# A change to a kernel

A Trainium2 kernel in Tile for eight cores. Each change is traced through the code before it is run; then its result is given, and at the end why.

## The inputs

From the reference program:

~~~python
D_MODEL = 1024
BATCH = 1
SEQ = 1024
DEPTH = 1
HEAD_DIM = 64
N_HEADS_DIL = 8
N_HEADS_FOX = 8
D_DIL = N_HEADS_DIL * HEAD_DIM
D_FOX = N_HEADS_FOX * HEAD_DIM
D_MIX = D_DIL + D_FOX
D_IN = 3 * D_DIL + 3 * D_FOX + N_HEADS_FOX
DILATED_BRANCHES = ((128, 1), (512, 4), (2048, 16))
SEG = 128
BLOCK_Q = 128
N_BUCKETS = 32
MAX_DISTANCE = 2048
N_GROUPS = 4
EXPERTS_PER_GROUP = 8
N_EXPERTS = N_GROUPS * EXPERTS_PER_GROUP
TOP_K_IN_GROUP = 2
D_EXPERT = 256
EPS = 1e-6
SCALE = HEAD_DIM ** -0.5
NEG_INF = -1e30
kernel_name = "hymba_dilated_fox_hmoe_layer"
_drawn_inputs = setup_float32
def setup_float32(seed: int = 0) -> dict:
    key = jax.random.key(0)
    ks = jax.random.split(key, 20)
    f32 = jnp.float32
    nrm = lambda k, shape, s: jax.random.normal(k, shape, f32) * s
    return {
        "x": nrm(ks[0], (BATCH, SEQ, D_MODEL), 1.0),
        "w_in": nrm(ks[1], (DEPTH, D_MODEL, D_IN), D_MODEL ** -0.5),
        "b_forget": 2.0 + nrm(ks[2], (DEPTH, N_HEADS_FOX), 0.5),
        "attn_norm": 1.0 + nrm(ks[3], (DEPTH, D_MODEL), 0.02),
        "out_norm_dil": 1.0 + nrm(ks[4], (DEPTH, D_DIL), 0.02),
        "out_norm_fox": 1.0 + nrm(ks[5], (DEPTH, D_FOX), 0.02),
        "w_out": nrm(ks[6], (DEPTH, D_MIX, D_MODEL), D_MIX ** -0.5),
        "ffn_norm": 1.0 + nrm(ks[7], (DEPTH, D_MODEL), 0.02),
        "w_router_group": nrm(ks[8], (DEPTH, D_MODEL, N_GROUPS), D_MODEL ** -0.5),
        "b_router_group": nrm(ks[9], (DEPTH, N_GROUPS), 0.01),
        "w_router_expert": nrm(ks[10], (DEPTH, D_MODEL, N_EXPERTS), D_MODEL ** -0.5),
        "b_router_expert": nrm(ks[11], (DEPTH, N_EXPERTS), 0.01),
        "w_expert_gate": nrm(ks[12], (DEPTH, N_EXPERTS, D_MODEL, D_EXPERT), D_MODEL ** -0.5),
        "w_expert_up": nrm(ks[13], (DEPTH, N_EXPERTS, D_MODEL, D_EXPERT), D_MODEL ** -0.5),
        "w_expert_down": nrm(ks[14], (DEPTH, N_EXPERTS, D_EXPERT, D_MODEL), D_EXPERT ** -0.5),
        "rel_bias": nrm(ks[15], (N_BUCKETS, N_HEADS_DIL), 0.5),
        "final_norm": 1.0 + nrm(ks[16], (D_MODEL,), 0.02),
    }
def setup_float32(seed=0):
    import zlib
    import numpy as np
    out = dict(_drawn_inputs(seed))
    spreads = {}
    factors = {'out_norm_dil': 3.134,
     'out_norm_fox': 3.173,
     'ffn_norm': 2.757,
     'b_router_group': 6.914,
     'b_router_expert': 4.002,
     'final_norm': 2.867}
    for name, (base, spread) in spreads.items():
        noise = np.random.default_rng([zlib.crc32(name.encode()), seed]).standard_normal(out[name].shape)
        drawn = base * np.exp(spread * noise) if base else spread * noise
        out[name] = __import__('jax').numpy.asarray(drawn.astype(out[name].dtype))
    for name, factor in factors.items():
        out[name] = (out[name] * factor).astype(out[name].dtype)
    return out
def setup_inputs():
    return {k: jnp.asarray(v).astype(jnp.bfloat16) for k, v in setup_float32(0).items()}
~~~

## The kernel

This version passes the check below. Parts that the changes do not touch are left out, as marked.

~~~python
import math
import numpy as np
import ml_dtypes
import concourse.bass as bass
from concourse.libnrt import PhysicalAddress, get_dma_mask_from_physical, logical_to_physical_core_id
from concourse import mybir
dt = mybir.dt
ALU = mybir.AluOpType
ACT = mybir.ActivationFunctionType
AX = mybir.AxisListType
BF, F16, F32, U32 = dt.bfloat16, dt.float16, dt.float32, dt.uint32
ALL = ("core_a", "core_b", "hbm")
GROUPS = [list(range(8))]
DBG = None
def input_shard_spec():
    return {}
def _bucket_tables():
    d = np.arange(-127, 1025)
    dc = np.maximum(d, 1).astype(np.float32)
    large = 16 + (np.log(dc / np.float32(16)) / np.float32(math.log(2048 / 16)) * np.float32(16)).astype(np.int32)
    bucket = np.where(d < 16, np.maximum(d, 0), np.minimum(large, 31))
    onehot = np.zeros((32, 1152), np.float32)
    onehot[bucket, np.arange(1152)] = 1.0
    onehot[:, d < 0] = 0.0
    cnt = ((d <= 128).astype(int) + ((d % 4 == 0) & (d <= 512)) + (d % 16 == 0)).astype(np.float64)
    logc = np.where((d >= 0) & (cnt > 0), np.log(np.maximum(cnt, 1)), -1e30).astype(np.float32)
    return onehot, logc[None, :]
def kernel(tc, ins, outs):
    nc = tc.nc
    pid = nc.partition_id()
    V, A, G, PE, SP = nc.vector, nc.scalar, nc.gpsimd, nc.tensor, nc.sync
    bf = ml_dtypes.bfloat16
    def dbg(name, ap):
        if DBG is not None and name in DBG:
            SP.dma_start(out=DBG[name], in_=ap)
# ... lines 36 to 40 left out
    iota_np = np.tile(np.arange(128, dtype=np.float32)[None, :], (128, 1))
# ... lines 42 to 54 left out
    before_d = nc.inline_tensor(before_np, name="before")
# ... lines 56 to 61 left out
    with (
        tc.sbuf_pool(name="per", bufs=1) as per,
        tc.tile_pool(name="dram", bufs=1, space=bass.MemoryType.DRAM) as dram,
    ):
        def P(shape, dtype, name, bufs=1):
            return per.tile(shape, dtype, name=name, tag=name, bufs=bufs)
        patt = tc.sbuf_pool(name="patt", bufs=1, side="right")
        at = patt.__enter__()
        pa = tc.sbuf_pool(name="pa", bufs=1)
        a = pa.__enter__()
        def T(shape, dtype, name, bufs=1):
            return a.tile(shape, dtype, name=name, tag=name, bufs=bufs)
# ... lines 74 to 77 left out
        def load_w(eng, i, k0=0, k1=8):
            eng.dma_start(
                out=wraw[:, k0:k1, i * 64 : (i + 1) * 64],
                in_=w_in[0, k0 * 128 : k1 * 128, bass.ds(pid * 64 + offs[i], 64)].rearrange("(k p) c -> p k c", p=128),
            )
        def load_xT(hf, k0, nk):
            SP.dma_start_transpose(
                out=xT[:, k0 : k0 + nk, hf * 512 : (hf + 1) * 512],
                in_=x_in[0, hf * 512 : (hf + 1) * 512, k0 * 128 : (k0 + nk) * 128],
            )
# ... lines 88 to 121 left out
        iota, valsc, identh = ch[:, 0:128], ch[:, 128:224], ch[:, 224:352]
        tile0, tile3, iotam = ch[:, 352:384], ch[:, 384:392], ch[:, 392:520]
        QH, QL, KH, KL = (P([128, 1024], BF, n) for n in ("QH", "QL", "KH", "KL"))
        VR, VL = P([128, 8, 128], F16, "VR"), P([128, 8, 128], F16, "VL")
        W = P([128, 1024], F32, "W")
        NB = P([128, 1024], F32, "NB")
# ... lines 128 to 133 left out
        bv = dram.tile([1, 1152], F32, name="bv", tag="bv")
        Y = [dram.tile([384, 1024], BF, name=f"Y{e}", tag=f"Y{e}") for e in range(3)]
        H2 = dram.tile([1024, 1026], BF, name="H2", tag="H2")
# ... lines 137 to 140 left out
        def wprep(c0, c1, eng):
            for k in range(8):
                A.activation(out=whi[:, k, c0:c1], in_=wraw[:, k, c0:c1], func=ACT.Copy, scale=an[:, k : k + 1])
                eng.scalar_tensor_tensor(out=wlo[:, k, c0:c1], in0=wraw[:, k, c0:c1], scalar=an[:, k : k + 1], in1=whi[:, k, c0:c1], op0=ALU.mult, op1=ALU.subtract)
# ... lines 145 to 161 left out
        def acc():
            return pss.tile([128, 512], F32, name="s", tag="s")
        def bank(pool, name):
            return pool.tile([128, 512], F32, name=name, tag=name)
# ... lines 166 to 181 left out
        def qkproj(hf):
            sl = slice(hf * 512, (hf + 1) * 512)
            pp = [acc(), acc()]
            for k in range(8):
                for c in range(2):
                    for j, w in enumerate([whi, wlo]):
                        PE.matmul(pp[c][:], w[:, k, c * 128 : (c + 1) * 128], xT[:, k, sl], start=(k == 0 and j == 0), stop=(k == 7 and j == 1))
            return pp
        def qkout(hf, pp):
            sl = slice(hf * 512, (hf + 1) * 512)
            rb_ = rbc[:, hf * 4 : hf * 4 + 4].rearrange("p r c -> p (r c)")
            t32 = [T([128, 512], F32, f"t32{c}") for c in range(2)]
            for c in range(2):
                V.scalar_tensor_tensor(out=t32[c][:], in0=pp[c][:], scalar=0.125 if c == 0 else 1.0, in1=rb_, op0=ALU.mult, op1=ALU.mult)
            for c, H in enumerate([QH, KH]):
                A.copy(H[:, sl], t32[c][:])
            for c, (H, L) in enumerate([(QH, QL), (KH, KL)]):
                (V if hf == 0 else G).tensor_tensor(out=L[:, sl], in0=t32[c][:], in1=H[:, sl], op=ALU.subtract)
        def vproj(tp):
            ps = pspt.tile([128, 2, 256], F32, name="pt", tag="pt")
            for u in range(2):
                t = tp * 2 + u
                for k in range(8):
                    for j, w in enumerate([whi, wlo]):
                        PE.matmul(ps[:, u, 0:129], xT[:, k, t * 128 : (t + 1) * 128], w[:, k, 256:385], start=(k == 0 and j == 0), stop=(k == 7 and j == 1))
            return ps
        def vout(tp, ps):
            for u in range(2):
                t = tp * 2 + u
                A.activation(out=VR[:, t, :], in_=ps[:, u, 0:128], func=ACT.Copy, scale=rstd[:, t, 0:1])
            for u in range(2):
                t = tp * 2 + u
                V.scalar_tensor_tensor(out=VL[:, t, :], in0=ps[:, u, 0:128], scalar=rstd[:, t, 0:1], in1=VR[:, t, :], op0=ALU.mult, op1=ALU.subtract)
            V.tensor_tensor(out=zf[:, tp * 2 : tp * 2 + 2], in0=ps[:, :, 128], in1=rstd[:, tp * 2 : tp * 2 + 2, 0], op=ALU.mult)
# ... lines 216 to 240 left out
        def biasvec():
            bvs = T([1, 1152], F32, "bvs")
            for c0 in range(0, 1152, 384):
                pb = bank(pso, "o")
                PE.matmul(pb[0:1, 0:384], rb[:], oh[:, c0 : c0 + 384], start=True, stop=True)
                V.tensor_tensor(out=bvs[:, c0 : c0 + 384], in0=pb[0:1, 0:384], in1=lc[:, c0 : c0 + 384], op=ALU.add)
            SP.dma_start(out=bv[:, :], in_=bvs[:])
            SP.dma_start(out=W[:], in_=bass.AP(bv.tensor, bv.offset, [[1, 128], [1, 1024]]))
        STEPS = [
# ... lines 250 to 252 left out
        def osum(h):
            if h not in opsum:
                opsum[h] = pso.tile([128, 8, 64], F32, name="o", tag="o")
            return opsum[h]
        bank_of, t_of, p_of, pt_of, ps_of, opsum = {}, {}, {}, {}, {}, {}
        def chunk(I, ci):
            n = (I + 1) * 128
            return (ci * 512, min(512, n - ci * 512)) if ci * 512 < n else None
        def s_mm(k, ci):
            work = [(h, I, chunk(I, ci)) for h, I in STEPS[k] if chunk(I, ci)]
            for h, I, _ in work:
                bank_of[h, I, ci] = acc()
            for j, (q_, k_) in enumerate([(QH, KH), (QL, KH), (QH, KL)]):
                for h, I, (c0, w) in work:
                    r = slice(h * 64, h * 64 + 64)
                    last = h == 1 and c0 + w == (I + 1) * 128
                    PE.matmul(bank_of[h, I, ci][:, 0:w], q_[r, I * 128 : (I + 1) * 128], k_[r, c0 : c0 + w], start=(j == 0), stop=(j == 2 and not last))
            for h, I, (c0, w) in work:
                if h == 1 and c0 + w == (I + 1) * 128:
                    PE.matmul(bank_of[h, I, ci][:, w - 128 : w], ident, mN, start=False, stop=True)
        def s_max(k, ci):
            for h, I in STEPS[k]:
# ... lines 275 to 277 left out
                if ci == 0:
                    t_of[h, I] = at.tile([128, 1024], F32, name=f"t{h}", tag=f"t{h}", bufs=2)
# ... lines 280 to 286 left out
        def s_exp(k):
            for h, I in STEPS[k]:
                n, ci = (I + 1) * 128, 1 if I >= 4 else 0
                p = p_of[h, I] = at.tile([128, 1024], F16, name=f"p{h}", tag=f"p{h}", bufs=3)
                A.activation(out=p[:, 0:n], in_=t_of[h, I][:, 0:n], func=ACT.Exp, scale=-1.0, bias=md[:, h, I, ci : ci + 1], accum_out=den[:, h, I : I + 1])
        def p_tr(h, I):
            pt = pt_of[h, I] = pspt.tile([128, 8, 128], F16, name="pt", tag="pt")
            for J in range(I + 1):
                PE.transpose(pt[:, J, :], p_of[h, I][:, J * 128 : (J + 1) * 128], identh)
        def p_ev(h, I):
            ps = ps_of[h, I] = at.tile([128, 8, 128], F16, name="pts", tag="pts", bufs=3)
            (A.copy if h == 1 and I >= 5 else V.tensor_copy)(ps[:, 0 : I + 1], pt_of[h, I][:, 0 : I + 1])
        def p_pv(h, I):
            o = osum(h)
            for J in range(I + 1):
                for v_ in (VR, VL):
                    PE.matmul(o[:, I, :], ps_of[h, I][:, J, :], v_[:, J, h * 64 : (h + 1) * 64], start=(J == 0 and v_ is VR), stop=(J == I and v_ is VL))
        def p_norm(h, I):
            for sl in {2: [slice(0, 3)], 5: [slice(5, 8)], 3: [slice(3, 5)]}.get(I, []):
                V.reciprocal(out=rden[:, h, sl], in_=den[:, h, sl])
                V.tensor_tensor(out=osend[h][:, sl], in0=opsum[h][:, sl], in1=rden[:, h, sl].unsqueeze(2).broadcast_to([128, sl.stop - sl.start, 64]), op=ALU.mult)
# ... lines 308 to 354 left out
        before = P([128, 8], BF, "before")
# ... lines 356 to 369 left out
        G.tensor_tensor(out=wrf[:], in0=wr[:], in1=fgc[:].unsqueeze(2).broadcast_to([128, 8, 36]), op=ALU.mult)
# ... lines 371 to 381 left out
        wo = at.tile([128, 8, 1024], BF, name="wo", tag="wo")
        G.tensor_copy(wo[0:1, 0, 0:1], KH[0:1, 0:1])
        SP.dma_start(out=wo[:], in_=ins["w_out"][0].rearrange("(k p) c -> p k c", p=128))
        wg = P([128, 4, 8, 256], BF, "wg")
        wu = P([128, 4, 8, 256], BF, "wu")
        wd = P([128, 4, 2, 1024], BF, "wd")
# ... lines 388 to 417 left out
        pa.__exit__(None, None, None)
        pb_ = tc.sbuf_pool(name="pb", bufs=1, reuse_waits="tile")
        b = pb_.__enter__()
        def B(shape, dtype, name, bufs=1):
            return b.tile(shape, dtype, name=name, tag=name, bufs=bufs)
        coll = tc.collective(replica_groups=GROUPS, shared_outs=[orecv[0][:], orecv[1][:]], sems=2)
        cc = coll.__enter__()
        V.tensor_scalar(out=padrow[:], in0=valsc[:, 0:1], scalar1=256.0, scalar2=None, op0=ALU.add)
        def send_o(h):
            inc_ = cc.remote_dma_broadcast_einops(orecv[h][:], osend[h][:], remote_sem=cc.sems[h], rearrange="R p S c -> S p R c")
            cc.wait_inc(cc.sems[h], inc_, acquire=[orecv[h][:]])
# ... lines 429 to 435 left out
        OH = [[B([128, 4, 128], BF, f"OH{h}{j}") for j in range(2)] for h in range(2)]
# ... lines 437 to 440 left out
        def m3():
            return bank(pso, "o")
        def tp3():
            return pspt.tile([128, 4, 128], F32, name="pt", tag="pt")
        if True:
            def osplit(h):
                of_ = orecv[h][:].rearrange("p r c -> p (r c)")
                for kk in range(0, 4, 2):
                    tp = tp3()
                    for k in range(kk, kk + 2):
                        PE.transpose(tp[:, k, :], of_[:, k * 128 : (k + 1) * 128], identf[:])
                    for k in range(kk, kk + 2):
                        A.activation(out=OH[h][0][:, k, :], in_=tp[:, k, :], func=ACT.Copy, scale=g2[:, h, k : k + 1])
                    for k in range(kk, kk + 2):
                        V.scalar_tensor_tensor(out=OH[h][1][:, k, :], in0=tp[:, k, :], scalar=g2[:, h, k : k + 1], in1=OH[h][0][:, k, :], op0=ALU.mult, op1=ALU.subtract)
            def onorm(h):
                junk3 = B([128, 8, 64], BF, "junk3", bufs=2)
                A.activation(out=junk3[:], in_=orecv[h][:], func=ACT.Square, accum_out=ssq3[:, h : h + 1])
                G.tensor_scalar(out=ssq3[:, h : h + 1], in0=ssq3[:, h : h + 1], scalar1=1.0 / 512, scalar2=eps_c, op0=ALU.mult, op1=ALU.add)
                G.tensor_tensor(out=rst3[:, h : h + 1], in0=ssq3[:, h : h + 1], in1=nhalf[:, 0:1], op=ALU.pow)
            def oproj(h, c, j):
                for k in range(4):
                    PE.matmul(yps[h][c][:], OH[h][j][:, k, :], wo[:, h * 4 + k, c * 512 : (c + 1) * 512], start=(j == 0 and k == 0), stop=(j == 1 and k == 3))
            def resid(c):
                cs = slice(c * 512, (c + 1) * 512)
                V.scalar_tensor_tensor(out=x1a[:, cs], in0=yps[0][c][:], scalar=rst3[:, 0:1], in1=xo[:, cs], op0=ALU.mult, op1=ALU.add)
            for e in range(3):
                SP.dma_start(out=Y[e][0:256, :].rearrange("(b p) c -> p b c", p=128), in_=zt[:].unsqueeze(1).broadcast_to([128, 2, 1024]))
            h2 = [B([128, 512], BF, f"h2{c}") for c in range(2)]
            msk = B([128, 8, 4], BF, "msk")
            cwl = B([128, 8, 4], F32, "cwl")
            mall = B([128, 8, 32], BF, "mall")
            coll = tc.collective(replica_groups=GROUPS, shared_outs=[H2[:, :], msk[:], cwl[:], mall[:]], sems=6)
            cc = coll.__enter__()
            inch = []
# ... lines 476 to 489 left out
            for c in range(2):
                cs = slice(c * 512, (c + 1) * 512)
                V.scalar_tensor_tensor(out=x1[:, cs], in0=yps[1][c][:], scalar=rst3[:, 1:2], in1=x1a[:, cs], op0=ALU.mult, op1=ALU.add)
                V.tensor_tensor(out=h2[c][:], in0=x1[:, cs], in1=fgb[:, cs], op=ALU.mult)
                inch.append(cc.remote_dma_broadcast_einops(H2[:, cs], h2[c][:], remote_sem=cc.sems[c], repeat="R p c -> S (R p) c"))
                junk4 = B([128, 512], BF, "junk4", bufs=2)
                tp = tp3()
                for k in range(4):
                    PE.transpose(tp[:, k, :], x1[:, (c * 4 + k) * 128 : (c * 4 + k + 1) * 128], identf[:])
                if c == 0:
                    oproj(1, 1, 1)
                A.activation(out=junk4[:], in_=x1[:, cs], func=ACT.Square, accum_out=ssq3[:, 2 + c : 3 + c])
                A.copy(x1T[:, c * 4 : c * 4 + 4], tp[:])
                if c == 0:
                    G.tensor_scalar(out=ssq3[:, 4:5], in0=ssq3[:, 2:3], scalar1=1.0 / 1024, scalar2=eps_c, op0=ALU.mult, op1=ALU.add)
# ... lines 505 to 518 left out
            sc = B([128, 16], F32, "sc")
            V.reduce_max(out=sc[:, 0:1], in_=lg[:, 0:4], axis=AX.X)
            V.tensor_scalar(out=sc[:, 1:2], in0=sc[:, 0:1], scalar1=-1.0, scalar2=None, op0=ALU.mult)
            ge = B([128, 4], F32, "ge")
            A.activation(out=ge[:], in_=lg[:, 0:4], func=ACT.Exp, bias=sc[:, 1:2], accum_out=sc[:, 2:3])
            pen = B([128, 4], F32, "pen")
            V.tensor_scalar(out=pen[:], in0=lg[:, 0:4], scalar1=sc[:, 0:1], scalar2=-1e30, op0=ALU.is_lt, op1=ALU.mult)
            sel = B([128, 4, 8], F32, "sel")
            V.tensor_tensor(out=sel[:], in0=lg[:, 4:36].rearrange("p (g e) -> p g e", g=4), in1=pen[:].unsqueeze(2).broadcast_to([128, 4, 8]), op=ALU.add)
            selv = sel[:].rearrange("p g e -> p (g e)")
            top = B([128, 8], F32, "top")
# ... lines 530 to 534 left out
            ee = B([128, 32], F32, "ee")
            A.activation(out=ee[:], in_=selv, func=ACT.Exp, bias=sc[:, 3:4])
            warm = B([128, 1], F32, "warm")
            A.activation(out=warm[:], in_=ee[:, 0:1], func=ACT.Silu)
            cw = B([128, 32], F32, "cw")
            V.scalar_tensor_tensor(out=cw[:], in0=selv, scalar=top[:, 1:2], in1=ee[:], op0=ALU.is_ge, op1=ALU.mult, accum_out=sc[:, 4:5])
# ... lines 541 to 544 left out
            incc = cc.remote_dma_broadcast_einops(cwl[:], cw[:], remote_sem=cc.sems[2], rearrange="R t (S e) -> S t R e")
            inca = cc.remote_dma_broadcast_einops(mall[:], smask[:], remote_sem=cc.sems[5], repeat="R p e -> S p R e")
            cc.wait_inc(cc.sems[0], inch[0], acquire=[H2[:, 0:512]])
            cc.wait_inc(cc.sems[1], inch[1], acquire=[H2[:, 512:1024]])
            cc.wait_inc(cc.sems[4], incr, acquire=[H2[:, 1024:1026]])
            cc.wait_inc(cc.sems[3], incm, acquire=[msk[:]])
            cc.wait_inc(cc.sems[2], incc, acquire=[cwl[:]])
            cc.wait_inc(cc.sems[5], inca, acquire=[mall[:]])
            coll.__exit__(None, None, None)
            manual = tc.manual_schedule(engines={mybir.EngineType.PE, mybir.EngineType.DVE, mybir.EngineType.Activation, mybir.EngineType.Pool})
            manual.__enter__()
            pp = m3()
            mflat = msk[:].rearrange("p t e -> p (t e)")
            PE.matmul(pp[:, 0:32], striu, mflat, start=True, stop=False)
            for t in range(7):
                PE.matmul(
                    pp[:, 4 * (t + 1) : 32].rearrange("p (t e) -> p t e", e=4), onesb,
                    msk[:, t, :].unsqueeze(1).broadcast_to([128, 7 - t, 4]), start=False, stop=(t == 6),
                )
            PE.matmul(pp[:, 32:64], striu, mflat, start=True, stop=True)
            V.scalar_tensor_tensor(out=pos[:], in0=mflat, scalar=-2048.0, in1=pp[:, 0:32], op0=ALU.mult, op1=ALU.add)
            pq = B([128, 32], F16, "pq")
            V.tensor_copy(pq[:], pp[:, 32:64])
            V.tensor_scalar(
                out=pos2[:].rearrange("p (e t) b -> p t e b", e=4), in0=pos[:].rearrange("p (t e) -> p t e", e=4).unsqueeze(3).broadcast_to([128, 8, 4, 2]),
                scalar1=2048.0, scalar2=None, op0=ALU.add,
            )
        for p in reversed(psum):
            p.__exit__(None, None, None)
        patt.__exit__(None, None, None)
        pc_ = tc.sbuf_pool(name="pc", bufs=1, reuse_waits="tile")
        b = pc_.__enter__()
        with (
            tc.psum_pool(name="ptx", bufs=2) as ptx,
            tc.psum_pool(name="pgu", bufs=2) as pgu,
            tc.psum_pool(name="pyd", bufs=3) as pyd,
            tc.psum_pool(name="pz", bufs=1) as pz,
        ):
            def tx32():
                return ptx.tile([128, 512], F32, name="tpx", tag="tpx")
            def tx():
                return tx32()[:].bitcast(BF).rearrange("p (k t) -> p k t", t=128)
            perm = B([128, 2, 128], BF, "perm")
            yperm = B([128, 2, 1024], BF, "yperm")
            idv = B([128, 4, 3], F32, "idv")
            ib = B([128, 4], F32, "ib")
            xr = B([128, 4], F32, "xr")
            gi = [B([128, 1], U32, f"gi{e}") for e in range(4)]
            si = [B([128, 1], U32, f"si{e}") for e in range(4)]
            xg, ohs, own, xt, slot_ps = [None] * 4, [None] * 4, [None] * 4, [None] * 4, [None]
            for e in range(4):
                oneh = ohs[e] = B([128, 8, 128], F16, f"oneh{e}")
                V.tensor_tensor(
                    out=oneh[:].rearrange("p t (a b) -> p t a b", b=2),
                    in0=iota.rearrange("p (a b) -> p a b", b=2).unsqueeze(1).broadcast_to([128, 8, 64, 2]),
                    in1=pos2[:, e * 8 : e * 8 + 8].unsqueeze(2).broadcast_to([128, 8, 64, 2]), op=ALU.is_equal,
                )
                pi = pgu.tile([128, 512], F32, name="pi", tag="pg")
                for t in range(8):
                    PE.matmul(pi[:, 0:1], oneh[:, t, :], valsc.rearrange("p (t e v) -> p t e v", t=8, e=4)[:, t, e, 0:1], start=(t == 0), stop=(t == 7))
                V.tensor_copy(gi[e][:], pi[:, 0:1])
                xg[e] = B([128, 1026], BF, f"xg{e}")
                G.indirect_dma_start(out=xg[e][:], out_offset=None, in_=H2[:, :], in_offset=bass.IndirectOffsetOnAxis(ap=gi[e][:, 0:1], axis=0))
            def slots():
                V.tensor_copy(vals[:, :, :, 2], cwl[:])
                q_ = pq[:].rearrange("p (t e) -> p t e", e=4)
                V.tensor_scalar(out=vals[:, :, :, 1], in0=q_, scalar1=31.5, scalar2=None, op0=ALU.is_lt)
                q3, hi3 = B([128, 8], F16, "q3"), B([128, 8], F16, "hi3")
                V.tensor_scalar(out=hi3[:], in0=q_[:, :, 3], scalar1=15.5, scalar2=112.0, op0=ALU.is_gt, op1=ALU.mult)
                V.tensor_tensor(out=q3[:], in0=q_[:, :, 3], in1=tile3, op=ALU.add)
                V.tensor_tensor(out=vals[:, :, 3, 0], in0=q3[:], in1=hi3[:], op=ALU.add)
                V.tensor_tensor(out=pq[:], in0=pq[:], in1=tile0, op=ALU.add)
                V.tensor_tensor(out=vals[:, :, 0:3, 0], in0=q_[:, :, 0:3], in1=vals[:, :, 0:3, 1], op=ALU.mult)
            def slots_pe():
                slot_ps[0] = pi = pgu.tile([128, 512], F32, name="pi", tag="pg")
                for e in range(4):
                    for t in range(8):
                        PE.matmul(pi[:, e * 3 : e * 3 + 3], ohs[e][:, t, :], vals[:, t, e, :], start=(t == 0), stop=(t == 7))
            def slots_a():
                pi = slot_ps[0]
                V.tensor_copy(idv[:].rearrange("p e v -> p (e v)"), pi[:, 0:12])
            def slots_b():
                V.tensor_scalar(out=ib[:], in0=idv[:, :, 1], scalar1=-1.0, scalar2=1.0, op0=ALU.mult, op1=ALU.add)
                V.scalar_tensor_tensor(out=ib[:], in0=ib[:], scalar=padrow[:, 0:1], in1=idv[:, :, 0], op0=ALU.mult, op1=ALU.add)
                for e in range(3):
                    V.tensor_copy(si[e][:], ib[:, e : e + 1])
                for a_ in range(2):
                    V.tensor_scalar(out=perm[:, a_, :], in0=iota, scalar1=float(128 * a_), scalar2=ib[:, 3:4], op0=ALU.add, op1=ALU.is_equal)
            def ranks():
                po = pgu.tile([128, 512], F32, name="pi", tag="pg")
                PE.matmul(po[:, 0:32], striu, smask[:], start=True, stop=True)
                qo = B([128, 32], F32, "qo")
                V.tensor_copy(qo[:], po[:, 0:32])
                qm = B([128, 32, 2], F16, "qm")
                V.scalar_tensor_tensor(
                    out=qm[:], in0=smask[:].unsqueeze(2).broadcast_to([128, 32, 2]), scalar=-256.0,
                    in1=qo[:].unsqueeze(2).broadcast_to([128, 32, 2]), op0=ALU.mult, op1=ALU.add,
                )
                return qo, qm
            def spill(qo):
                mw = B([128, 8, 32], BF, "mw")
                G.tensor_tensor(out=mw[:], in0=mall[:], in1=before[:].unsqueeze(2).broadcast_to([128, 8, 32]), op=ALU.mult)
                po = pgu.tile([128, 512], F32, name="pi", tag="pg")
                for t in range(8):
                    PE.matmul(po[:, 0:32], onesb, mw[:, t, :], start=(t == 0), stop=(t == 7))
                ov = B([128, 32], BF, "ov")
                gpos = B([128, 32], F32, "gpos")
                V.tensor_tensor(out=gpos[:], in0=po[:, 0:32], in1=qo[:], op=ALU.add)
                V.tensor_scalar(out=ov[:], in0=gpos[:], scalar1=127.5, scalar2=None, op0=ALU.is_gt)
                V.scalar_tensor_tensor(out=ov[:], in0=qo[:], scalar=31.5, in1=ov[:], op0=ALU.is_gt, op1=ALU.max)
                V.tensor_tensor(out=ov[:], in0=ov[:], in1=smask[:], op=ALU.mult)
                pn = pgu.tile([128, 512], F32, name="pi", tag="pg")
                PE.matmul(pn[0:1, 0:32], onesb[:, 0:1], ov[:], start=True, stop=True)
                flag = B([1, 32], F32, "flag")
                V.tensor_scalar(out=flag[:], in0=pn[0:1, 0:32], scalar1=1.0, scalar2=None, op0=ALU.min)
                nspill = B([1, 2], F32, "nspill")
                V.reduce_sum(out=nspill[:, 0:1], in_=flag[:], axis=AX.X)
                nsi = B([1, 1], mybir.dt.int32, "nsi")
                V.tensor_copy(nsi[:], nspill[:, 0:1])
                return ov, flag, nsi
            def xscale(e):
                V.tensor_tensor(out=xr[:, e : e + 1], in0=xg[e][:, 1024:1025], in1=xg[e][:, 1025:1026], op=ALU.add)
                V.tensor_scalar(out=xg[e][:, 0:1024], in0=xg[e][:, 0:1024], scalar1=xr[:, e : e + 1], scalar2=None, op0=ALU.mult)
            def xpose(e):
                tp = tx()
                for k in range(8):
                    PE.transpose(tp[:, k, :], xg[e][:, k * 128 : (k + 1) * 128], ident)
                xgT = B([128, 8, 128], BF, "xgT", bufs=2)
                V.tensor_copy(xgT[:, 0:5], tp[:, 0:5])
                A.copy(xgT[:, 5:8], tp[:, 5:8])
                return xgT
            def gateup(e, xgT):
                pg = pgu.tile([128, 512], F32, name="pg", tag="pg")[:].rearrange("p (a b) -> p a b", b=128)
                sg = B([128, 2, 128], F32, "sg", bufs=2)
                he = B([128, 2, 128], BF, "he", bufs=2)
                for c in range(2):
                    for q, wt in ((0, wg), (1, wu)):
                        for k in range(8):
                            PE.matmul(pg[:, q * 2 + c, :], wt[:, e, k, c * 128 : (c + 1) * 128], xgT[:, k, :], start=(k == 0), stop=(k == 7))
                    A.activation(out=sg[:, c], in_=pg[:, c, :], func=ACT.Silu)
                    V.tensor_tensor(out=he[:, c], in0=sg[:, c], in1=pg[:, 2 + c, :], op=ALU.mult)
                return he
            def down(e, he):
                ys = B([128, 1024], BF, "ys", bufs=2)
                for c in range(2):
                    yp = pyd.tile([128, 512], F32, name="yp", tag="yp")
                    for k in range(2):
                        PE.matmul(yp[:], he[:, k, :], wd[:, e, k, c * 512 : (c + 1) * 512], start=(k == 0), stop=(k == 1))
                    if c == 0:
                        A.activation(out=ys[:, 0:512], in_=yp[:], func=ACT.Copy, scale=idv[:, e, 2:3])
                    else:
                        V.tensor_scalar(out=ys[:, 512:1024], in0=yp[:], scalar1=idv[:, e, 2:3], scalar2=None, op0=ALU.mult)
                return ys
            def scatter(e, ys):
                G.indirect_dma_start(
                    out=Y[e][:, :], out_offset=bass.IndirectOffsetOnAxis(ap=si[e][:, 0:1], axis=0), in_=ys[:], in_offset=None, oob_is_err=True,
                )
                send(e)
            def send(e):
                i_ = cc.remote_dma_broadcast_einops(yr[e][:], Y[e][0:256, :], remote_sem=cc.sems[e], rearrange="R (S q) (j c) -> S (j q) R c", sizes={"j": 4})
                cc.wait_inc(cc.sems[e], i_, acquire=[yr[e][:]])
            def permute(e, ys):
                for a_ in range(2):
                    for c in range(2):
                        yp = pyd.tile([128, 512], F32, name="yp", tag="yp") if a_ == 0 else tx32()
                        PE.matmul(yp[:], perm[:, a_, :], ys[:, c * 512 : (c + 1) * 512], start=True, stop=True)
                        if c == 0:
                            A.copy(yperm[:, a_, 0:512], yp[:])
                        else:
                            V.tensor_copy(yperm[:, a_, 512:1024], yp[:])
                i_ = 0
                for j in range(4):
                    i_ += cc.remote_dma_broadcast_einops(
                        yr[e][32 * j : 32 * j + 32], yperm[:, :, j * 256 : (j + 1) * 256], remote_sem=cc.sems[e], rearrange="R (S u) a c -> S (a u) R c",
                    )
                cc.wait_inc(cc.sems[e], i_, acquire=[yr[e][:]])
            def ownhot(e):
                own[e] = B([128, 8, 128], BF, f"own{e}")[:] if e < 2 else xg[e - 2][:, 0:1024].rearrange("p (x q) -> p x q", q=128)
                V.tensor_tensor(
                    out=own[e].rearrange("p x (a b) -> p x a b", b=2),
                    in0=iotam.rearrange("p (a b) -> p a b", b=2).unsqueeze(1).broadcast_to([128, 8, 64, 2]),
                    in1=qm[:].rearrange("p (x e) b -> p x e b", e=4)[:, :, e, :].unsqueeze(2).broadcast_to([128, 8, 64, 2]), op=ALU.is_equal,
                )
            def route(e):
                rp = tx()
                for R in range(8):
                    PE.transpose(rp[:, R, :], own[e][:, R, :], ident)
                A.copy(ohT[e][:, 0:4], rp[:, 0:4])
                A.copy(ohT[e][:, 4:8], rp[:, 4:8])
            def combine(e):
                for R in range(8):
                    for j in range(4):
                        r = slice(32 * j, 32 * j + 32)
                        PE.matmul(z[j][:, 0:256], ohT[e][r, R, :], yr[e][r, R, :], start=(e == 0 and R == 0), stop=(e == 3 and R == 7))
            def spilled(cnt, ov, flag):
                seq = B([1, 32], F32, "seq")
                V.tensor_tensor_scan(out=seq[:], data0=one32, data1=flag[:], initial=0.0, op0=ALU.mult, op1=ALU.add)
                V.tensor_tensor(out=seq[:], in0=seq[:], in1=flag[:], op=ALU.mult)
                pick = B([1, 32, 32], F32, "pick")
                V.tensor_tensor(
                    out=pick[:], in0=seq[:].unsqueeze(1).broadcast_to([1, 32, 32]),
                    in1=iota32[:, 1:33].unsqueeze(2).broadcast_to([1, 32, 32]), op=ALU.is_equal,
                )
                V.tensor_tensor(out=pick[:], in0=pick[:], in1=iota32[:, 0:32].unsqueeze(1).broadcast_to([1, 32, 32]), op=ALU.mult)
                lst = B([1, 32], F32, "lst")
                V.reduce_sum(out=lst[:], in_=pick[:], axis=AX.X)
                lsti = B([1, 32], mybir.dt.int32, "lsti")
                V.tensor_copy(lsti[:], lst[:])
                cwo = B([128, 32], F32, "cwo")
                V.tensor_tensor(out=cwo[:], in0=cw[:], in1=ov[:], op=ALU.mult)
                hb = of
                V.scalar_tensor_tensor(out=hb[:], in0=x1[:], scalar=rst3[:, 2:3], in1=fgb[:], op0=ALU.mult, op1=ALU.mult)
                tp = tx()
                for k in range(8):
                    PE.transpose(tp[:, k, :], hb[:, k * 128 : (k + 1) * 128], ident)
                hT = B([128, 8, 128], BF, "hT")
                V.tensor_copy(hT[:], tp)
                sg_, su_, sd_ = wg[:, 0], wu[:, 0], wd[:, 0]
                with tc.For_i(0, cnt, 1) as i:
                    ex = nc.values_load(lsti[0:1, bass.ds(i, 1)], min_val=0, max_val=31)
                    SP.dma_start(out=sg_, in_=ins["w_expert_gate"][0, bass.ds(ex, 1)].rearrange("o (k p) c -> p (o k) c", p=128))
                    SP.dma_start(out=su_, in_=ins["w_expert_up"][0, bass.ds(ex, 1)].rearrange("o (k p) c -> p (o k) c", p=128))
                    SP.dma_start(out=sd_, in_=ins["w_expert_down"][0, bass.ds(ex, 1)].rearrange("o (k p) c -> p (o k) c", p=128))
                    wcol = B([128, 1], F32, "wcol")
                    V.tensor_copy(wcol[:], cwo[:, bass.ds(ex, 1)])
                    pg = pgu.tile([128, 512], F32, name="pg", tag="pg")[:].rearrange("p (a b) -> p a b", b=128)
                    sg = B([128, 2, 128], F32, "ssg")
                    he = B([128, 2, 128], BF, "she")
                    for c in range(2):
                        for q, wt in ((0, sg_), (1, su_)):
                            for k in range(8):
                                PE.matmul(pg[:, q * 2 + c, :], wt[:, k, c * 128 : (c + 1) * 128], hT[:, k, :], start=(k == 0), stop=(k == 7))
                        A.activation(out=sg[:, c], in_=pg[:, c, :], func=ACT.Silu)
                        V.tensor_tensor(out=he[:, c], in0=sg[:, c], in1=pg[:, 2 + c, :], op=ALU.mult)
                    for c in range(2):
                        yp = pyd.tile([128, 512], F32, name="yp", tag="yp")
                        for k in range(2):
                            PE.matmul(yp[:], he[:, k, :], sd_[:, k, c * 512 : (c + 1) * 512], start=(k == 0), stop=(k == 1))
                        cs = slice(c * 512, (c + 1) * 512)
                        V.scalar_tensor_tensor(out=x1[:, cs], in0=yp[:], scalar=wcol[:, 0:1], in1=x1[:, cs], op0=ALU.mult, op1=ALU.add)
            yr = [B([128, 8, 256], BF, f"yr{e}") for e in range(4)]
            ohT = [B([128, 8, 128], BF, f"ohT{e}") for e in range(4)]
            fin = B([128, 8, 1024], BF, "fin")
            x2 = x1a
            of = B([128, 1024], BF, "of")
            ssq5 = B([128, 8], F32, "ssq5")
            r5 = B([128, 1], F32, "r5")
            coll = tc.collective(replica_groups=GROUPS, shared_outs=[t_[:] for t_ in yr] + [fin[:]], sems=8)
            cc = coll.__enter__()
            slots()
            qo, qm = ranks()
            ownhot(0)
            ownhot(1)
            route(0)
            route(1)
            slots_pe()
            for e in range(2):
                xscale(e)
                if e == 0:
                    slots_a()
                xt[e] = xpose(e)
            slots_b()
            he = [None] * 4
            he[0] = gateup(0, xt[0])
            for e in range(3):
                if e + 2 < 4:
                    xscale(e + 2)
                    xt[e + 2] = xpose(e + 2)
                if e == 1:
                    ownhot(2)
                if e == 2:
                    ownhot(3)
                he[e + 1] = gateup(e + 1, xt[e + 1])
                scatter(e, down(e, he[e]))
                if e == 1:
                    ov, flag, nsi = spill(qo)
            lasty = down(3, he[3])
            route(2)
            route(3)
            permute(3, lasty)
            cnt = nc.values_load(nsi[0:1, 0:1], min_val=0, max_val=32)
            with tc.If(cnt > 0):
                spilled(cnt, ov, flag)
            z = [pool.tile([128, 512], F32, name=tag, tag=tag) for pool, tag in ((pgu, "pg"), (pgu, "pg"), (pyd, "yp"), (pz, "fl"))]
            for e in range(3):
                combine(e)
                fl = tx32()
                for _ in range(2):
                    PE.matmul(fl[:], lasty[:, 0:128], lasty[:, 0:512], start=True, stop=True)
            combine(3)
            for c in range(4):
                cs = slice(c * 256, (c + 1) * 256)
                V.tensor_tensor(out=x2[:, cs], in0=z[c][:, 0:256], in1=x1[:, cs], op=ALU.add)
                junk5 = B([128, 256], BF, "junk5", bufs=2)
                A.activation(out=junk5[:], in_=x2[:, cs], func=ACT.Square, accum_out=ssq5[:, c : c + 1])
            for c in range(4):
                cs = slice(c * 256, (c + 1) * 256)
                if c == 0:
                    V.tensor_scalar(out=ssq5[:, 4:5], in0=ssq5[:, 0:1], scalar1=1.0 / 1024, scalar2=eps_c, op0=ALU.mult, op1=ALU.add)
                else:
                    V.scalar_tensor_tensor(out=ssq5[:, 4 + c : 5 + c], in0=ssq5[:, c : c + 1], scalar=1.0 / 1024, in1=ssq5[:, 3 + c : 4 + c], op0=ALU.mult, op1=ALU.add)
                if c in (0, 3):
                    cs = slice(c // 3 * 256, c // 3 * 256 + 256)
                    V.tensor_tensor(out=x2[:, cs], in0=x2[:, cs], in1=ngb[:, cs], op=ALU.mult)
            G.tensor_tensor(out=r5[:], in0=ssq5[:, 7:8], in1=nhalf[:, 0:1], op=ALU.pow)
            for c in range(4):
                cs = slice(c * 256, (c + 1) * 256)
                if c == 0:
                    V.tensor_scalar(out=of[:, cs], in0=x2[:, cs], scalar1=r5[:, 0:1], scalar2=None, op0=ALU.mult)
                elif c == 1:
                    A.activation(out=of[:, cs], in_=x2[:, cs], func=ACT.Copy, scale=r5[:, 0:1])
                else:
                    V.scalar_tensor_tensor(out=of[:, cs], in0=x2[:, cs], scalar=r5[:, 0:1], in1=ngb[:, cs], op0=ALU.mult, op1=ALU.mult)
            manual.__exit__(None, None, None)
            out_v = outs[0][0].rearrange("(r p) c -> p r c", p=128)
            for arm in tc.SwitchCoreId([mybir.EngineType.Pool, mybir.EngineType.SP]):
                rank = arm.logical % 8
                to = logical_to_physical_core_id(arm.logical - rank, arm.node_id_4, trn_type="TRN2")
# ... lines 863 to 865 left out
                for c in range(4):
                    cs = slice(c * 256, (c + 1) * 256)
                    cc.remote_dma(
                        fin[:, rank, cs], of[:, cs], remote_sem=cc.sems[4 + c], pid=to_pa.pnc, routing_id=to_pa.rid,
                        dma_engine_mask=sum(1 << q for q in queues),
                    )
                if rank == 0:
                    for c in range(4):
                        cs = slice(c * 256, (c + 1) * 256)
                        cc.wait_inc(cc.sems[4 + c], 64, acquire=[fin[:, :, cs]])
                        SP.dma_start(out=out_v[:, :, cs], in_=fin[:, :, cs])
            coll.__exit__(None, None, None)
        pc_.__exit__(None, None, None)
        pb_.__exit__(None, None, None)
~~~

## The check

Each version is built for the chip and then run in the instruction-level simulator with its race detector on. The run must end, and the outputs must be finite and agree with the reference within bounds. A version can fail by a data race, a semaphore race, a deadlock, NaN or inf, wrong values, a read of memory that it has not written, or a refusal by the build. The simulator fills memory that was never written with NaN and refuses most reads of bytes that still belong to an earlier tile. Tile gives a tile its slot at its first write; tiles of one tag take their slots in the order in which the code first writes them, while other ready work may be reordered; a deadlock over slots is found when the kernel is built.

## Change 1, to the kernel above

~~~diff
--- before.py
+++ after.py
@@ -591,18 +591,20 @@
             xr = B([128, 4], F32, "xr")
             gi = [B([128, 1], U32, f"gi{e}") for e in range(4)]
             si = [B([128, 1], U32, f"si{e}") for e in range(4)]
-            xg, ohs, own, xt, slot_ps = [None] * 4, [None] * 4, [None] * 4, [None] * 4, [None]
-            for e in range(4):
-                oneh = ohs[e] = B([128, 8, 128], F16, f"oneh{e}")
+            gu, he, xt_ps, rt_ps, ys, yd = {}, {}, {}, {}, {}, {}
+            xg, ohs, own, xt, id_ps, slot_ps = [None] * 4, [None] * 4, [None] * 4, [None] * 4, [None] * 4, [None]
+            def slothot(e):
+                ohs[e] = B([128, 8, 128], F16, f"oneh{e}")
                 V.tensor_tensor(
-                    out=oneh[:].rearrange("p t (a b) -> p t a b", b=2),
+                    out=ohs[e][:].rearrange("p t (a b) -> p t a b", b=2),
                     in0=iota.rearrange("p (a b) -> p a b", b=2).unsqueeze(1).broadcast_to([128, 8, 64, 2]),
                     in1=pos2[:, e * 8 : e * 8 + 8].unsqueeze(2).broadcast_to([128, 8, 64, 2]), op=ALU.is_equal,
                 )
-                pi = pgu.tile([128, 512], F32, name="pi", tag="pg")
+                id_ps[e] = pi = pgu.tile([128, 512], F32, name="pi", tag="pg")
                 for t in range(8):
-                    PE.matmul(pi[:, 0:1], oneh[:, t, :], valsc.rearrange("p (t e v) -> p t e v", t=8, e=4)[:, t, e, 0:1], start=(t == 0), stop=(t == 7))
-                V.tensor_copy(gi[e][:], pi[:, 0:1])
+                    PE.matmul(pi[:, 0:1], ohs[e][:, t, :], valsc.rearrange("p (t e v) -> p t e v", t=8, e=4)[:, t, e, 0:1], start=(t == 0), stop=(t == 7))
+            def gather(e):
+                V.tensor_copy(gi[e][:], id_ps[e][:, 0:1])
                 xg[e] = B([128, 1026], BF, f"xg{e}")
                 G.indirect_dma_start(out=xg[e][:], out_offset=None, in_=H2[:, :], in_offset=bass.IndirectOffsetOnAxis(ap=gi[e][:, 0:1], axis=0))
             def slots():
@@ -641,73 +643,74 @@
                     in1=qo[:].unsqueeze(2).broadcast_to([128, 32, 2]), op0=ALU.mult, op1=ALU.add,
                 )
                 return qo, qm
-            def spill(qo):
-                mw = B([128, 8, 32], BF, "mw")
-                G.tensor_tensor(out=mw[:], in0=mall[:], in1=before[:].unsqueeze(2).broadcast_to([128, 8, 32]), op=ALU.mult)
-                po = pgu.tile([128, 512], F32, name="pi", tag="pg")
+            mw = B([128, 8, 32], BF, "mw")
+            gpos = B([128, 32], F32, "gpos")
+            ov = B([128, 32], BF, "ov")
+            flag = B([1, 32], F32, "flag")
+            nspill = B([1, 2], F32, "nspill")
+            nsi = B([1, 1], mybir.dt.int32, "nsi")
+            def spill():
+                po = pz.tile([128, 512], F32, name="fl", tag="fl")
                 for t in range(8):
                     PE.matmul(po[:, 0:32], onesb, mw[:, t, :], start=(t == 0), stop=(t == 7))
-                ov = B([128, 32], BF, "ov")
-                gpos = B([128, 32], F32, "gpos")
+                yield
                 V.tensor_tensor(out=gpos[:], in0=po[:, 0:32], in1=qo[:], op=ALU.add)
                 V.tensor_scalar(out=ov[:], in0=gpos[:], scalar1=127.5, scalar2=None, op0=ALU.is_gt)
                 V.scalar_tensor_tensor(out=ov[:], in0=qo[:], scalar=31.5, in1=ov[:], op0=ALU.is_gt, op1=ALU.max)
                 V.tensor_tensor(out=ov[:], in0=ov[:], in1=smask[:], op=ALU.mult)
-                pn = pgu.tile([128, 512], F32, name="pi", tag="pg")
+                yield
+                pn = pz.tile([128, 512], F32, name="fl", tag="fl")
                 PE.matmul(pn[0:1, 0:32], onesb[:, 0:1], ov[:], start=True, stop=True)
-                flag = B([1, 32], F32, "flag")
+                yield
                 V.tensor_scalar(out=flag[:], in0=pn[0:1, 0:32], scalar1=1.0, scalar2=None, op0=ALU.min)
-                nspill = B([1, 2], F32, "nspill")
                 V.reduce_sum(out=nspill[:, 0:1], in_=flag[:], axis=AX.X)
-                nsi = B([1, 1], mybir.dt.int32, "nsi")
                 V.tensor_copy(nsi[:], nspill[:, 0:1])
-                return ov, flag, nsi
+                yield
             def xscale(e):
                 V.tensor_tensor(out=xr[:, e : e + 1], in0=xg[e][:, 1024:1025], in1=xg[e][:, 1025:1026], op=ALU.add)
                 V.tensor_scalar(out=xg[e][:, 0:1024], in0=xg[e][:, 0:1024], scalar1=xr[:, e : e + 1], scalar2=None, op0=ALU.mult)
             def xpose(e):
-                tp = tx()
+                xt_ps[e] = tp = tx()
                 for k in range(8):
                     PE.transpose(tp[:, k, :], xg[e][:, k * 128 : (k + 1) * 128], ident)
-                xgT = B([128, 8, 128], BF, "xgT", bufs=2)
-                V.tensor_copy(xgT[:, 0:5], tp[:, 0:5])
-                A.copy(xgT[:, 5:8], tp[:, 5:8])
-                return xgT
-            def gateup(e, xgT):
-                pg = pgu.tile([128, 512], F32, name="pg", tag="pg")[:].rearrange("p (a b) -> p a b", b=128)
-                sg = B([128, 2, 128], F32, "sg", bufs=2)
-                he = B([128, 2, 128], BF, "he", bufs=2)
+            def xevac(e):
+                xt[e] = B([128, 8, 128], BF, "xgT", bufs=2)
+                V.tensor_copy(xt[e][:, 0:5], xt_ps[e][:, 0:5])
+                A.copy(xt[e][:, 5:8], xt_ps[e][:, 5:8])
+            def gateup(e):
+                gu[e] = pgu.tile([128, 512], F32, name="pg", tag="pg")
+                for q, wt in ((0, wg), (1, wu)):
+                    for c in range(2):
+                        cs = slice(q * 256 + c * 128, q * 256 + c * 128 + 128)
+                        for k in range(8):
+                            PE.matmul(gu[e][:, cs], wt[:, e, k, c * 128 : (c + 1) * 128], xt[e][:, k, :], start=(k == 0), stop=(k == 7))
+            def act(e):
+                sg = B([128, 256], F32, "sg", bufs=2)
+                he[e] = B([128, 2, 128], BF, "he", bufs=2)
+                A.activation(out=sg[:], in_=gu[e][:, 0:256], func=ACT.Silu)
+                V.tensor_tensor(out=he[e][:].rearrange("p k t -> p (k t)"), in0=sg[:], in1=gu[e][:, 256:512], op=ALU.mult)
+            def down(e):
                 for c in range(2):
-                    for q, wt in ((0, wg), (1, wu)):
-                        for k in range(8):
-                            PE.matmul(pg[:, q * 2 + c, :], wt[:, e, k, c * 128 : (c + 1) * 128], xgT[:, k, :], start=(k == 0), stop=(k == 7))
-                    A.activation(out=sg[:, c], in_=pg[:, c, :], func=ACT.Silu)
-                    V.tensor_tensor(out=he[:, c], in0=sg[:, c], in1=pg[:, 2 + c, :], op=ALU.mult)
-                return he
-            def down(e, he):
-                ys = B([128, 1024], BF, "ys", bufs=2)
-                for c in range(2):
-                    yp = pyd.tile([128, 512], F32, name="yp", tag="yp")
+                    yd[e, c] = yp = pyd.tile([128, 512], F32, name="yp", tag="yp")
                     for k in range(2):
-                        PE.matmul(yp[:], he[:, k, :], wd[:, e, k, c * 512 : (c + 1) * 512], start=(k == 0), stop=(k == 1))
-                    if c == 0:
-                        A.activation(out=ys[:, 0:512], in_=yp[:], func=ACT.Copy, scale=idv[:, e, 2:3])
-                    else:
-                        V.tensor_scalar(out=ys[:, 512:1024], in0=yp[:], scalar1=idv[:, e, 2:3], scalar2=None, op0=ALU.mult)
-                return ys
-            def scatter(e, ys):
+                        PE.matmul(yp[:], he[e][:, k, :], wd[:, e, k, c * 512 : (c + 1) * 512], start=(k == 0), stop=(k == 1))
+            def yevac(e):
+                ys[e] = B([128, 1024], BF, "ys", bufs=2)
+                A.activation(out=ys[e][:, 0:512], in_=yd[e, 0][:], func=ACT.Copy, scale=idv[:, e, 2:3])
+                V.tensor_scalar(out=ys[e][:, 512:1024], in0=yd[e, 1][:], scalar1=idv[:, e, 2:3], scalar2=None, op0=ALU.mult)
+            def scatter(e):
                 G.indirect_dma_start(
-                    out=Y[e][:, :], out_offset=bass.IndirectOffsetOnAxis(ap=si[e][:, 0:1], axis=0), in_=ys[:], in_offset=None, oob_is_err=True,
+                    out=Y[e][:, :], out_offset=bass.IndirectOffsetOnAxis(ap=si[e][:, 0:1], axis=0), in_=ys[e][:], in_offset=None, oob_is_err=True,
                 )
                 send(e)
             def send(e):
                 i_ = cc.remote_dma_broadcast_einops(yr[e][:], Y[e][0:256, :], remote_sem=cc.sems[e], rearrange="R (S q) (j c) -> S (j q) R c", sizes={"j": 4})
                 cc.wait_inc(cc.sems[e], i_, acquire=[yr[e][:]])
-            def permute(e, ys):
+            def permute(e):
                 for a_ in range(2):
                     for c in range(2):
-                        yp = pyd.tile([128, 512], F32, name="yp", tag="yp") if a_ == 0 else tx32()
-                        PE.matmul(yp[:], perm[:, a_, :], ys[:, c * 512 : (c + 1) * 512], start=True, stop=True)
+                        yp = pyd.tile([128, 512], F32, name="yp", tag="yp") if a_ + c < 2 else pz.tile([128, 512], F32, name="fl", tag="fl")
+                        PE.matmul(yp[:], perm[:, a_, :], ys[e][:, c * 512 : (c + 1) * 512], start=True, stop=True)
                         if c == 0:
                             A.copy(yperm[:, a_, 0:512], yp[:])
                         else:
@@ -726,9 +729,11 @@
                     in1=qm[:].rearrange("p (x e) b -> p x e b", e=4)[:, :, e, :].unsqueeze(2).broadcast_to([128, 8, 64, 2]), op=ALU.is_equal,
                 )
             def route(e):
-                rp = tx()
+                rt_ps[e] = rp = tx()
                 for R in range(8):
                     PE.transpose(rp[:, R, :], own[e][:, R, :], ident)
+            def revac(e):
+                rp = rt_ps[e]
                 A.copy(ohT[e][:, 0:4], rp[:, 0:4])
                 A.copy(ohT[e][:, 4:8], rp[:, 4:8])
             def combine(e):
@@ -791,37 +796,70 @@
             r5 = B([128, 1], F32, "r5")
             coll = tc.collective(replica_groups=GROUPS, shared_outs=[t_[:] for t_ in yr] + [fin[:]], sems=8)
             cc = coll.__enter__()
+            G.tensor_tensor(out=mw[:], in0=mall[:], in1=before[:].unsqueeze(2).broadcast_to([128, 8, 32]), op=ALU.mult)
+            slothot(0)
+            slothot(1)
+            gather(0)
+            slothot(2)
+            gather(1)
+            slothot(3)
+            gather(2)
+            qo, qm = ranks()
+            gather(3)
             slots()
-            qo, qm = ranks()
+            slots_pe()
             ownhot(0)
+            route(0)
+            revac(0)
+            xscale(0)
+            xpose(0)
+            slots_a()
+            sp = spill()
+            next(sp)
+            xscale(1)
+            xpose(1)
+            xevac(0)
+            gateup(0)
+            xevac(1)
+            xscale(2)
+            xpose(2)
+            slots_b()
             ownhot(1)
-            route(0)
             route(1)
-            slots_pe()
-            for e in range(2):
-                xscale(e)
-                if e == 0:
-                    slots_a()
-                xt[e] = xpose(e)
-            slots_b()
-            he = [None] * 4
-            he[0] = gateup(0, xt[0])
-            for e in range(3):
-                if e + 2 < 4:
-                    xscale(e + 2)
-                    xt[e + 2] = xpose(e + 2)
-                if e == 1:
-                    ownhot(2)
-                if e == 2:
-                    ownhot(3)
-                he[e + 1] = gateup(e + 1, xt[e + 1])
-                scatter(e, down(e, he[e]))
-                if e == 1:
-                    ov, flag, nsi = spill(qo)
-            lasty = down(3, he[3])
+            gateup(1)
+            act(0)
+            xevac(2)
+            revac(1)
+            down(0)
+            xscale(3)
+            xpose(3)
+            act(1)
+            yevac(0)
+            scatter(0)
+            gateup(2)
+            xevac(3)
+            next(sp)
+            down(1)
+            ownhot(2)
+            act(2)
+            yevac(1)
+            scatter(1)
+            next(sp)
+            gateup(3)
+            next(sp)
+            down(2)
+            ownhot(3)
+            act(3)
+            yevac(2)
+            scatter(2)
             route(2)
+            down(3)
             route(3)
-            permute(3, lasty)
+            yevac(3)
+            lasty = ys[3]
+            permute(3)
+            revac(2)
+            revac(3)
             cnt = nc.values_load(nsi[0:1, 0:1], min_val=0, max_val=32)
             with tc.If(cnt > 0):
                 spilled(cnt, ov, flag)
~~~

### Trace

1. The diff, hunk by hunk.
   - Hunk 1 splits the per-expert loop into `slothot(e)` (V one-hot, PE matmul into a `pg` bank) and `gather(e)` (V copy to `gi`, Pool indirect DMA into `xg`), and adds dicts.
   - Hunk 2 makes `spill` a generator. `po` and `pn` move from tag `pg` to `fl` (`pz`, one bank), its tiles are created outside, and the `mw` product moves out.
   - Hunk 2 also splits `xpose`/`xevac`, `gateup`/`act` and `down`/`yevac`. `sg` becomes [128,256], and the last bank of `permute` becomes `fl`.
   - Hunk 3 splits `route`/`revac`.
   - Hunk 4 rewrites the call order and puts the gathers after `coll.__enter__()`.

2. Names. `spill` reads `qo`, which is bound by `qo, qm = ranks()` before `sp = spill()`. It yields four times. `next(sp)` occurs four times: after `spill()`, after `xevac(3)`, after `scatter(1)`, after `gateup(3)`. No StopIteration arises, and the final segment writes `nsi` before `values_load`. `spilled` assigns its own local `he` and `sg`, so the outer dict is untouched. `lasty = ys[3]` precedes `combine`. `tx()` returns a view, so `xt_ps[e][:, 0:5]` and `rp[:, 0:4]` are legal.

3. Could two `pg` slots tie up PE and V? The `pg` sequence is pi0, pi1, pi2, pi3, ranks po, slots pi, gu0, gu1, gu2, gu3, then z[0], z[1].
   - V order begins oneh0, oneh1, gi0, oneh2, gi1, oneh3, gi2, qo, qm, gi3, slots.
   - pi2 needs gi0, whose producer pi0 is earlier on PE. pi3 needs gi1. The ranks bank needs gi2, which needs pi2.
   - The slots bank is the one freed by qo; qo needs only the ranks matmul, already ahead on PE. gu0 takes the bank freed by gi3, which follows qm on V, gu1 the one freed by `slots_a`.
   - gu2 needs `act(0)` and gu3 needs `act(1)`; both are written earlier. The z banks need `act(2)` and `act(3)`.
   Each release is written before the first write that needs it, and its inputs come from earlier instructions.

4. Same question for `tpx`, two banks. The sequence is route0, xpose0, xpose1, xpose2, route1, xpose3, route2, route3.
   - xpose1 needs `revac(0)`. xpose2 needs `xevac(0)`, and route1 needs `xevac(1)`, written just after gateup(0).
   - xpose3 needs `xevac(2)` (or `revac(1)`); on A the order is silu0, xevac2, revac1. silu0 needs gateup(0) only.
   - route2 and route3 take banks freed by `revac(1)` and `xevac(3)`. They stay held through `permute(3)`, which formerly took `tx32()` twice. Does permute still want one? `if a_ + c < 2 else pz.tile(...)` gives yp, yp, yp, fl, so none. `revac(2)` and `revac(3)` then follow before `spilled` and the first `fl = tx32()`.

5. `yp`, three banks: down(0) takes two and down(1) needs three plus one freed by `yevac(0)`, which is written before it. down(2) comes after `yevac(1)`, down(3) after `yevac(2)`, and permute's three after `yevac(3)`, with one bank idle. `fl`: spill po is read by `gpos` before pn's matmul; pn is read by `flag` before permute (1,1); that is copied by V before z[3]'s first matmul. Orders hold.

6. SBUF rotations of two. xgT2 reuses xgT0 after gateup(0), and `xevac(2)` follows gateup(1). xgT3 reuses xgT1 after gateup(1), and `xevac(3)` follows. he2 follows down(0); he3 (`act(3)`) follows down(1). ys2 waits for the scatter(0) DMA read, ys3 for scatter(1). Could that DMA wait on something behind it? Pool holds mw, gathers 0..3, then scatters in order, and `si` comes from `slots_b` before scatter(0). There is no loop.

7. Is `act` numerically the same? Old gate for c lay at `pg[:, c, :]` and up at `pg[:, 2 + c, :]`. New columns are `q*256 + c*128`, so gate is 0:256 and up 256:512. `he` viewed "p k t -> p (k t)" puts c at k. Shapes are [128,256] on all three operands, with only one PSUM input to V, as the Trainium skill's PSUM page requires. The bank is 512 fp32, exactly 2 KiB.

8. Do four accumulation groups in a bank harm each other? Each starts at k==0 after the previous group has ended; `first_mm` clears bits, not data, as the Trainium skill's PSUM page says. The same holds for the slots columns, e groups of t in order. pn writes row 0 only and reads row 0 only. z starts with its own clearing matmul.

9. Bank sharing between engines. `xevac` reads one bank from V and from A; that page names read-with-read a collision. These are two accesses of one tile on different engines, which Tile's bank-level dependency tracking serializes. `act` reads the gu bank on A and then on V, and V needs A's `sg`, so that pair is ordered by data. `yevac` reads two different banks.

10. Moved reads. `slots_pe` needs `vals` (written by `slots()` before it) and all four `ohs`, written in `slothot`. `ownhot(0)` needs qm from ranks. `slots_a` precedes `slots_b` and `yevac(0)`, which scales by `idv`. `ownhot(2)` overwrites xg[0] after xpose(0), and `ownhot(3)` overwrites xg[1] after xpose(1); `xscale(3)` touches xg[3] only. `perm` is written in `slots_b`, before permute. `mw` is written first on Pool from `mall`, which `wait_inc(cc.sems[5], ..., acquire=[mall[:]])` already admitted, and its operands are SBUF.

11. Does moving the gathers inside the collective expose H2? H2 was acquired in three column pieces by the earlier collective's waits, before `coll.__exit__`. Nobody writes H2 again: the new `shared_outs` are yr and fin. `send(e)` keeps its order 0, 1, 2, then permute on sems 3, and each semaphore serves a single expert's buffer. Entry now precedes the gathers on Pool; readiness of yr depends on earlier owners of that memory, not on the gathers, so no cycle shows.

12. Space: the tile set in `pc` is the same; `sg` at 2*128 fp32 equals 256 fp32. PSUM remains 2+2+3+1 banks.

13. Weighing. No fault was found. The riskiest new accesses are the one-bank `fl` use and the two routes holding both `tpx` banks over permute; `if a_ + c < 2 else pz.tile(...)` with the fourth `next(sp)` ahead of it closes them. The remaining doubt lies in how collective entry interacts with the later gathers. The forecast is a pass.

Verdict before the run: it passes the check (chance of passing: 85 in 100).

### Result

The version passed the check.

## Why change 1 passed

A near version deadlocked:

~~~text
concourse.bass_interp.DeadlockException: Deadlock detected!
Tile tpx_1753 (needed by I-1754, InstMatmult from kernel.py::713) is waiting for a slot of tag 'tpx' (without tag= or offset=, a tile's tag is its name) of pool 'ptx' (bufs=2); all of that tag's slots are held by tpx_1720, tpx_1735.
If the tiles on a line above must be live at the same time, raise bufs= for their tag or give some of them another tag.
Core 0, ins I-1755, InstTensorCopy from kernel.py::715 deadlocked waiting for instruction I-1754, InstMatmult from kernel.py::713 to complete in instruction I-1755
[cut]
~~~

From that version to this one:

~~~diff
--- before.py
+++ after.py
@@ -710,5 +710,5 @@
                 for a_ in range(2):
                     for c in range(2):
-                        yp = pyd.tile([128, 512], F32, name="yp", tag="yp") if a_ == 0 else tx32()
+                        yp = pyd.tile([128, 512], F32, name="yp", tag="yp") if a_ + c < 2 else pz.tile([128, 512], F32, name="fl", tag="fl")
                         PE.matmul(yp[:], perm[:, a_, :], ys[e][:, c * 512 : (c + 1) * 512], start=True, stop=True)
                         if c == 0:
~~~

The easiest place to break was `permute(3)`. With the new order, `route(2)` and `route(3)` fill both `tpx` banks, and `revac(2)` and `revac(3)`, which empty them, are written after `permute(3)`. If `permute` asked for a `tpx` bank, its PE matmul would wait for a release by `revac`. Those copies sit on A behind `permute`'s `A.copy(yperm[:, a_, 0:512], yp[:])`, which waits for that matmul.

The near version did this with `if a_ == 0 else tx32()`. Its message names `tpx_1753`, needed by matmul I-1754, with all slots held by `tpx_1720` and `tpx_1735`, and a copy waiting for I-1754. By the line numbers of the diff, 713 is `permute`'s matmul and 715 its `A.copy`, so the holders are the last two `tpx` tiles written before it, those of `route(2)` and `route(3)`.

The line `if a_ + c < 2 else pz.tile(...)` removes the need: `permute` takes yp, yp, yp, fl. After `down(3)` one yp bank is idle and `yevac(3)` frees the others. The `fl` bank is free because the fourth `next(sp)` has read `pn` earlier.

In the earlier kernel `tx32()` was safe because `route` evacuated its bank itself. The rule, from the message and the code: when all of a tag's slots are held, at least one of them must be released by work that is not queued behind the instruction asking for one. The near version gives no program; behaviour on a chip is not run.

The trace in hindsight. The forecast was right. Step 4 decided it: it recounted the `tpx` sequence, saw the routes hold both banks through `permute(3)`, and closed it with the new allocation line. Step 5 is false where it says "down(1) needs three plus one freed by `yevac(0)`": each `down` takes two banks, so `down(1)` takes the one idle bank plus one freed. The conclusion there survives. Step 3's `pg` list and step 5's `yp` count also leave out the banks that `spilled` takes inside the `If`, after `permute(3)` and before `z`; each is read within `spilled`, so those orders hold too. The result settles step 13's doubt about collective entry before the gathers, for the simulator. No step rested on a guess about left-out lines.

To carry over. When a bank's evacuation is split from its fill and moved later, list every request for the same tag between the two; each needs a slot that is free or is released by work not queued behind that request, or another tag, because the postponed copy may be queued behind that request's own consumer.
